# A change to a kernel

A Trainium2 kernel in raw Bass. Each change is traced through the code before it is run; then its result is given, and at the end why.

## The inputs

From the reference program:

~~~python
D_MODEL = 1024
BATCH = 1
SEQ = 512
DEPTH = 2
N_MIXERS = 3
N_A = len(range(0, DEPTH, N_MIXERS))
N_B = len(range(1, DEPTH, N_MIXERS))
N_C = len(range(2, DEPTH, N_MIXERS))
N_SUBLAYERS = 3
N_MOD = 3
CONV_WIDTH = 31
N_HEADS = 16
HEAD_DIM = D_MODEL // N_HEADS
Q_BLOCK = 128
POOL_WINDOWS = (2, 4, 8, 16)
POOL_GROUPS = len(POOL_WINDOWS)
POOL_GROUP_DIM = D_MODEL // POOL_GROUPS
D_FF = ((8 * D_MODEL // 3 + 127) // 128) * 128
EPS = 1e-6
kernel_name = "hybrid_conv_stickbreak_pool_macaron"
_drawn_inputs = setup_inputs
def setup_inputs(seed: int = 0) -> dict:
    key = jax.random.key(seed)
    ks = jax.random.split(key, 26)
    n = lambda k, shape, s: jax.random.normal(k, shape, jnp.float32) * s
    D, F, G = D_MODEL, D_FF, POOL_GROUP_DIM
    return {
        "x": n(ks[0], (BATCH, SEQ, D), 1.0),
        "c": n(ks[1], (BATCH, D), 1.0),
        "cond_w": n(ks[2], (D, D), D ** -0.5),
        "cond_b": n(ks[3], (D,), 0.02),
        "ada_w": n(ks[4], (DEPTH, D, N_SUBLAYERS * N_MOD * D), 0.1 * D ** -0.5),
        "ada_b": n(ks[5], (DEPTH, N_SUBLAYERS * N_MOD * D), 0.02),
        "norm_g": 1.0 + n(ks[6], (DEPTH, N_SUBLAYERS, D), 0.02),
        "ffn_w1": n(ks[7], (DEPTH, 2, D, F), D ** -0.5),
        "ffn_w3": n(ks[8], (DEPTH, 2, D, F), D ** -0.5),
        "ffn_w2": n(ks[9], (DEPTH, 2, F, D), F ** -0.5),
        "a_w_in": n(ks[10], (N_A, D, 2 * D), D ** -0.5),
        "a_b_in": n(ks[11], (N_A, 2 * D), 0.02),
        "a_dw": n(ks[12], (N_A, CONV_WIDTH, D), CONV_WIDTH ** -0.5),
        "a_dw_b": n(ks[13], (N_A, D), 0.02),
        "a_ln_g": 1.0 + n(ks[14], (N_A, D), 0.02),
        "a_ln_b": n(ks[15], (N_A, D), 0.02),
        "a_w_out": n(ks[16], (N_A, D, D), D ** -0.5),
        "a_b_out": n(ks[17], (N_A, D), 0.02),
        "b_w_qkv": n(ks[18], (N_B, D, 3 * D), D ** -0.5),
        "b_q_g": 1.0 + n(ks[19], (N_B, HEAD_DIM), 0.02),
        "b_k_g": 1.0 + n(ks[20], (N_B, HEAD_DIM), 0.02),
        "b_w_o": n(ks[21], (N_B, D, D), D ** -0.5),
        "p_w": n(ks[22], (N_C, POOL_GROUPS, G, G), G ** -0.5),
        "p_b": n(ks[23], (N_C, POOL_GROUPS, G), 0.02),
        "p_scale": 1.0 + n(ks[24], (N_C, D), 0.1),
    }
def setup_inputs(seed=0):
    import zlib
    import numpy as np
    out = dict(_drawn_inputs(seed))
    spreads = {}
    factors = {'cond_b': 8.0,
     'a_b_in': 4.394,
     'a_ln_g': 4.194,
     'a_ln_b': 4.71,
     'a_b_out': 2.816,
     'b_q_g': 8.0,
     'b_k_g': 22.63}
    for name, (base, spread) in spreads.items():
        noise = np.random.default_rng([zlib.crc32(name.encode()), seed]).standard_normal(out[name].shape)
        drawn = base * np.exp(spread * noise) if base else spread * noise
        out[name] = __import__('jax').numpy.asarray(drawn.astype(out[name].dtype))
    for name, factor in factors.items():
        out[name] = (out[name] * factor).astype(out[name].dtype)
    return out
~~~

## The kernel

This version passes the check below. Parts that the changes do not touch are left out, as marked.

~~~python
from contextlib import ExitStack
import numpy as np
import concourse.bass as bass
from concourse import mybir
F32 = mybir.dt.float32
F32R = mybir.dt.float32r
ALU = mybir.AluOpType
ACT = mybir.ActivationFunctionType
P = 128
S = 512
D = 1024
F = 2816
KD = D // P
KF = F // P
HF = KF // 2
W = 31
TP = [8] * 6 + [11, 16]
TG = [9] * 6 + [6, 3]
TV = [31 - p - g for p, g in zip(TP, TG)]
NPROD = 8
HEADS = 16
HD = D // HEADS
EPS = 1e-6
EXP_LN_SET = 6
NEG = -1.0e30
SLAB = KD * 2 * P
DOWN = HF * P
GW = 512
NFFN = 4
PIECE = [slice(512, 1280), slice(0, 512)]
QL = S + (S - P) + P + (S - 2 * P)
N_UP = [0, 50, 88, 142]
N_DOWN = [n + KF for n in N_UP]
N_CONV = N_DOWN[0] + 2 * KD
N_OUT = N_CONV + KD
N_QKV = N_DOWN[2] + 2 * KD
N_WO = N_QKV + 12
assert N_UP[1] == N_OUT + 4 and N_UP[2] == N_DOWN[1] + 2 * KD and N_UP[3] == N_WO + 4
VEC = {}
# ... lines 40 to 44 left out
NVEC = _at
START_ROWS = [6, 6, 6, 7, 7, 7]
STEP0 = sum(START_ROWS)
Q_FFN = [6, 20, 31]
Q_BODIES = [11, 11, 7, 0]
N_SPLIT = [0, 10, 20]
Q_DOWN = 17
def trunk(nc, x_in, up_in, down_in, mix_in, ada_in, vec_in, dw_in, con_in, ind_in, sel_in, out):
    ctx = ExitStack()
    with ctx:
        def sb(name, shape, dt=F32):
            return ctx.enter_context(nc.sbuf_tensor(name, shape, dt))
        def sem(name):
            return ctx.enter_context(nc.semaphore(name))
        x = sb("x", [P, KD, S])
        h_hi = sb("h_hi", [P, KD, S], F32R)
        h_lo = sb("h_lo", [P, KD, S], F32R)
        act_tmp = sb("act_tmp", [P, 2, S])
        with nc.sbuf_tensor("sq_tmp", [P, 2, S], F32) as sq_tmp:
# ... lines 64 to 85 left out
        wsp = [w0, None]
        with ExitStack() as scope:
            def ov(name, shape, dt=F32):
                return scope.enter_context(nc.sbuf_tensor(name, shape, dt))
# ... lines 90 to 103 left out
            v_odd = ov("v_odd", [P, S])
            v_pool = ov("v_pool", [P, 2, S])
            v_sum = ov("v_sum", [P, S])
            prod = ov("prod", [P, NPROD, S])
            taps_w = ov("taps_w", [P, 2, 2, max(TP) * P], F32R)
            dw = ov("dw", [P, KD, W])
            dw_hi = ov("dw_hi", [P, KD, W], F32R)
            dw_lo = ov("dw_lo", [P, KD, W])
        with ExitStack() as scope:
            sp_abs = ov("sp_abs", [P, 2, QL])
            sp_hi = ov("sp_hi", [P, QL], F32R)
            sp_lo = ov("sp_lo", [P, QL], F32R)
            a_hi = ov("a_hi", [P, QL], F32R)
            a_lo = ov("a_lo", [P, QL], F32R)
            ov("pad_c", [P, S])
            qk = ov("qk", [P, 2 * KD, S])
            v_hi = ov("v_hi", [P, 4, D], F32R)
            v_lo = ov("v_lo", [P, 4, D], F32R)
            qk_s = ov("qk_s", [P, 2, 4, S], F32R)
            con = ov("con", [P, 4, P], F32R)
            a_f = ov("a_f", [P, QL])
        with ExitStack() as scope:
            ov("pad_d", [P, 3 * SLAB])
            sel = ov("sel", [32, KD, P], F32R)
            ov("pad_e", [P, KD * P])
            ov("pad_f", [P, 2 * KD * S + 2 * 4 * D])
            y = ov("y", [32, 4, S])
            y_hi = ov("y_hi", [32, S], F32R)
            y_lo = ov("y_lo", [32, S], F32R)
            sel_f = ov("sel_f", [32, KD, P])
            ov("pad_g", [P, 4 * P])
            con_f = ov("con_f", [P, 4, P])
            ind = ov("ind", [P, KD, 32])
        ps = ctx.enter_context(nc.psum_tensor("ps", [P, 8, S], F32))
        pair = [[ps[:, 0, :], ps[:, 1, :]], [ps[:, 2, :], ps[:, 3, :]]]
        down_ps = [ps[:, 4, :], ps[:, 5, :]]
        row = ps[:, 6, :]
        ada_ps = ps[:, 7, 0:8]
        mean_row = ps[:, 7, :]
        zps = ps[:, :, :].rearrange("p b s -> p (b s)")
# ... lines 144 to 153 left out
        lo_done = sem("lo_done")
        slab_done = sem("slab_done")
        half_done = sem("half_done")
# ... lines 157 to 213 left out
        bc_done = sem("bc_done")
        qkn_done = sem("qkn_done")
# ... lines 216 to 218 left out
        z_done = sem("z_done")
        ln_step = sem("ln_step")
# ... lines 221 to 224 left out
        cum_done = sem("cum_done")
        a_done = sem("a_done")
        ahi_done = sem("ahi_done")
        alo_done = sem("alo_done")
        av_done = sem("av_done")
        ohi_done = sem("ohi_done")
        o_done = sem("o_done")
        block = ctx.enter_context(nc.Block())
        def vcol(name, i, n=1):
            return vec[:, VEC[name] + i:VEC[name] + i + n]
        def mod(layer, sub, which, i=0, n=KD):
            at = ((layer * 3 + sub) * 3 + which) * KD + i
            return mods[:, at:at + n]
        def f32(ap):
            return ap.bitcast(F32)
        def z_of(t, p):
            base = 3 * S * (t % 2)
            return zps[:, base + PIECE[p].start:base + PIECE[p].stop]
        def pool_steps(c, j):
            return sum(TG[:c]) - c + max(1, j)
        def h_parts(m):
            return 4 * m + (4 if m > 2 else 0)
        def h_odd_parts(m):
            return 4 * m - (4 if m > 2 else 0)
        def ss_steps(m):
            return 6 * m - (3 if m > 2 else 0)
        def t_buf(c):
            return (sq_tmp if c % 4 >= 2 else act_tmp)[:, c % 2, :]
        @block.sync
        def _(sp):
            def load(n, src, cols=SLAB):
                if n >= 2:
                    sp.wait_ge(lo_done, n - 1)
                sp.dma_start(raw[n % 2][:, 0:cols], src).then_inc(raw_s[n % 2], 16)
            def load_ada(a):
                sp.wait_ge(ada_step, 4 * a + (STEP0 - 48))
                sp.dma_start(ada_raw[:, :, :].rearrange("p k n -> p (k n)"), ada_in[a, :, :]).then_inc(ada_s, 16)
            def up_loads(j, i, ada):
                for s in range(2):
                    sp.wait_ge(lo_done, N_UP[j] + 2 * i + s + 1)
                    sp.dma_start(raw[s][:, :], up_in[KF * j + 2 * i + 2 + s, :, :]).then_inc(raw_s[s], 16)
                    if ada:
                        load_ada(2 * (Q_FFN[j] + i) + s)
            def ffn_loads(j):
# ... lines 269 to 279 left out
                for lo_i, hi_i in ((1, 7), (7, KD)) if j == 0 else ((1, KD),):
                    with sp.Fori(lo_i, hi_i) as i:
                        for s in range(2):
                            sp.wait_ge(lo_done, N_DOWN[j] + 2 * i - 1 + s)
                            sp.dma_start(raw[s][:, 0:DOWN], down_in[2 * KD * j + 2 * i + s, :, :]) \
                                .then_inc(raw_s[s], 16)
                        if hi_i == 7:
                            load_ada(2 * Q_DOWN - 1 + i)
            sp.dma_start(vec[:, :], vec_in).then_inc(vec_s, 16)
            sp.dma_start(ident[:, :], con_in[:, 0, :]).then_inc(vec_s, 16)
            for a in range(12):
                g = a // 2 - 3
                if a >= 6:
                    sp.wait_ge(ada_step, sum(START_ROWS[:g]) + (START_ROWS[g] if a % 2 else 4))
                if a >= 6 and a % 2:
                    sp.wait_ge(start_pe, g + 1)
                sp.dma_start(stage[a % 6][:, :, :].rearrange("p k n -> p (k n)"), ada_in[a, :, :]) \
                    .then_inc(stage_s[a % 6], 16)
                if a == 5:
                    for i in range(2):
                        sp.dma_start(x[:, 4 * i:4 * i + 4, :], x_in[:, 4 * i:4 * i + 4, :]).then_inc(x_in_s[i], 16)
            for s in range(2):
                load(N_UP[0] + s, up_in[s, :, :])
            ffn_loads(0)
            for c in range(KD):
                load(N_CONV + c, mix_in[c, :, :])
                if c == 1:
                    sp.wait_ge(x_done, KD)
                    sp.dma_start(dw[:, :, :], dw_in).then_inc(dw_s, 16)
            for i in range(4):
                load(N_OUT + i, mix_in[8 + i, :, :])
# ... lines 311 to 315 left out
            ffn_loads(2)
            for s in range(12):
                load(N_QKV + s, mix_in[12 + s, :, :])
                if s == 1:
                    sp.wait_ge(x_done, 4 * KD)
                    sp.dma_start(con_f[:, :, :], con_in).then_inc(con_s, 16)
                    sp.dma_start(ind[:, :, :], ind_in).then_inc(con_s, 16)
                    sp.dma_start(sel_f[:, :, :], sel_in).then_inc(con_s, 16)
            load(N_WO, mix_in[24, :, :])
            sp.wait_ge(av_done, HEADS)
            for i in range(1, 4):
                load(N_WO + i, mix_in[24 + i, :, :])
            for s in range(2):
                load(N_UP[3] + s, up_in[3 * KF + s, :, :])
            ffn_loads(3)
            for d in range(KD):
                sp.wait_ge(x_done, 5 * KD + d + 1)
                sp.dma_start(out[:, d, :], x[:, d, :]).then_inc(out_s, 16)
            sp.wait_ge(out_s, 16 * KD)
        @block.gpsimd
        def _(pool):
            pool.memset(eps_col, EPS).then_inc(ones_done, 1)
            pool.memset(ones[:, :], 1.0).then_inc(ones_done, 1)
            def squares(m, c):
                if c == 0 or c == KD - 1:
                    return
                pool.wait_ge(sq_done, KD * m + c + 1)
                if c > 1:
                    pool.wait_ge(ss_step, ss_steps(m) + c - 1)
                a = sq_tmp[:, 0, :] if c == 1 else ss[:, :]
                pool.tensor_tensor(ss[:, :], a, sq_tmp[:, c % 2, :], ALU.add).then_inc(ss_step, 1)
            def h_odds(m):
                for c in range(1, KD, 2):
                    pool.wait_ge(hhi_done, KD * m + c + 1)
                    pool.tensor_tensor(h_lo[:, c, :], t_buf(c), f32(h_hi[:, c, :]), ALU.subtract) \
                        .then_inc(h_odd_done, 1)
            def acc_lows(j, n):
                with pool.Fori(0, n) as i:
                    pool.wait_ge(acch_done, i + (N_SPLIT[j] + 1))
                    pool.tensor_tensor(acc_lo, ada_acc[:, :], f32(acc_hi), ALU.subtract).then_inc(accl_done, 1)
# ... lines 356 to 362 left out
            def v_add(c):
                pool.wait_ge(v_done, c + 1)
                if c > 1:
                    pool.wait_ge(vsum_step, c - 1)
                a = v[:, 0, :] if c == 1 else v_sum[:, :]
                pool.tensor_tensor(v_sum[:, :], a, v[:, c, :], ALU.add).then_inc(vsum_step, 1)
            pool.wait_ge(dws_done, 2)
            def tap_matrices(c):
                if c >= 2:
                    pool.wait_ge(tapp_done, c - 1)
                for part, weight in ((0, f32(dw_hi[:, c, W - TP[c]:])), (1, dw_lo[:, c, W - TP[c]:])):
                    pool.tensor_tensor(
                        taps_w[:, c % 2, part, 0:TP[c] * P].rearrange("p (t m) -> p t m", t=TP[c]),
                        ident[:, :].rearrange("p (t m) -> p t m", t=1).broadcast_to((P, TP[c], P)),
                        weight.rearrange("p (t m) -> p t m", m=1).broadcast_to((P, TP[c], P)),
                        ALU.mult).then_inc(tapw_done, 1)
# ... lines 379 to 406 left out
            def sp_low(t):
                pool.wait_ge(sphi_done, 2 * t + 1)
                if t >= 1:
                    pool.wait_ge(cum_done, 2 * t)
                pool.tensor_tensor(sp_lo[:, PIECE[0]], sp_abs[:, t % 2, PIECE[0]], f32(sp_hi[:, PIECE[0]]),
                                   ALU.subtract).then_inc(splo_b_done, 1)
            def a_low(t):
                pool.wait_ge(ahi_done, t + 1)
                if t >= 1:
                    pool.wait_ge(av_done, t)
                pool.tensor_tensor(a_lo[:, :], a_f[:, :], f32(a_hi[:, :]), ALU.subtract).then_inc(alo_done, 1)
# ... lines 418 to 426 left out
        def _(act):
            def hi(n, cols=SLAB):
                act.wait_ge(raw_s[n % 2], 16 * (n // 2 + 1))
                if n >= 2:
                    act.wait_ge(slab_done, n - 1)
                act.activation(wsp[n % 2][:, 0, 0:cols], raw[n % 2][:, 0:cols], ACT.Copy).then_inc(hi_done, 1)
            def square(m, c, src, ready, value):
                act.wait_ge(ready, value)
                if m == 2:
                    act.activation(prod[:, c, :], src, ACT.Square).then_inc(sq_done, 1)
                    return
                if c >= 2:
                    act.wait_ge(ss_step, ss_steps(m) + max(1, c - 2))
                act.activation(sq_tmp[:, c % 2, :], src, ACT.Square).then_inc(sq_done, 1)
            def table():
                act.wait_ge(ones_done, 2)
                act.activation(st[:, 20:21], ones[:, 0:1], ACT.Sqrt)
            def root(m):
                act.wait_ge(stat_done, m + 1)
                act.activation(st[:, 4:8], row[:, 0:4], ACT.Sqrt, bias=eps_col, scale=1.0 / D) \
                    .then_inc(sqrt_done, 1)
            def h_his(m, layer, sub):
                for c in range(KD):
                    act.wait_ge(t_done, KD * m + c + 1)
                    shift = mod(layer, sub, 0, c, 1)
                    if c % 2:
                        act.activation(t_buf(c), t_buf(c), ACT.Identity, bias=shift).then_inc(hsum_done, 1)
                        act.wait_ge(hsum_done, h_odd_parts(m) + c // 2 + 1)
                        act.activation(h_hi[:, c, :], t_buf(c), ACT.Copy).then_inc(hhi_done, 1)
                    else:
                        act.activation(h_hi[:, c, :], t_buf(c), ACT.Identity, bias=shift).then_inc(hhi_done, 1)
            def up_step(j, i, s, split=True, ada=False):
                n = N_UP[j] + 2 * i + s
                if ada and s == 0:
                    act.wait_ge(ada_step, 8 * (Q_FFN[j] + i) + (STEP0 - 48))
                    act.activation(acc_hi, ada_acc[:, :], ACT.Copy).then_inc(acch_done, 1)
                act.wait_ge(slab_done, n + 1)
                act.activation(act_tmp[:, s, :], pair[s][0], ACT.Silu).then_inc(silu_done, 1)
                act.wait_ge(g_full, KF * j + 2 * i + s + 1)
                act.activation(g_hi[:, 2 * i + s, :], act_tmp[:, s, :], ACT.Copy).then_inc(ghi_done, 1)
                if split:
                    act.wait_ge(raw_s[s], 16 * (N_UP[j] // 2 + 2) + 16 * i)
                    act.activation(wsp[s][:, 0, :], raw[s][:, :], ACT.Copy).then_inc(hi_done, 1)
# ... lines 470 to 539 left out
            def out_steps(n0, m, nxt):
                for i in range(4):
                    if i < 2:
                        hi(n0 + i + 2)
                    elif i == 2:
                        hi(nxt)
                    for d in (2 * i, 2 * i + 1):
                        square(m, d, x[:, d, :], x_done, KD * (m - 2) + d + 1)
                hi(nxt + 1)
# ... lines 549 to 558 left out
            def y_root(g):
                act.wait_ge(yv_done, g + 1)
                act.activation(y[:, 1, :], y[:, 0, :], ACT.Sqrt).then_inc(ysq_done, 1)
            for s in range(12):
# ... lines 563 to 570 left out
                else:
                    act.wait_ge(slab_done, N_QKV + s + 1)
                    for b in range(2):
                        act.activation(v_hi[:, 2 * b:2 * b + 2, 256 * (s - 8):256 * (s - 7)],
# ... lines 575 to 580 left out
            def o_high(t):
                act.wait_ge(av_done, t + 1)
                q = slice(HD * (t % 2), HD * (t % 2) + HD)
                act.activation(h_hi[q, t // 2, :], ps[q, 6 + t % 2, :], ACT.Copy).then_inc(ohi_done, 1)
            def weights(t):
                for p in range(2):
                    act.wait_ge(cum_done, 2 * t + p + 1)
                    if t >= 1 and p == 0:
                        act.wait_ge(ahi_done, t)
                        act.wait_ge(alo_done, t)
                    act.activation(a_f[:, PIECE[p]], z_of(t, p), ACT.Exp).then_inc(a_done, 1)
            act.add_instruction(mybir.InstLoadActFuncSet(
                name=nc.get_next_instruction_name(), engine=mybir.EngineType.Activation, act_func_set_id=EXP_LN_SET))
            for t in range(HEADS):
                if t == 0:
                    act.wait_ge(slab_done, N_QKV + 12)
                for p in range(2):
                    w = sp_abs[:, t % 2, PIECE[p]]
                    act.wait_ge(z_done, 2 * t + p + 1)
                    if t >= 2:
                        act.wait_ge((splo_b_done, splo_a_done)[p], t - 1)
                    act.activation(w, z_of(t, p), ACT.Abs).then_inc(ln_step, 1)
                    act.wait_ge(ln_step, 6 * t + 3 * p + 1)
                    act.activation(w, w, ACT.Exp, scale=-1.0).then_inc(ln_step, 1)
                    act.wait_ge(ln_step, 6 * t + 3 * p + 2)
                    act.activation(w, w, ACT.Ln, bias=ones[:, 0:1]).then_inc(ln_step, 1)
                if t >= 1:
                    weights(t - 1)
                if t >= 2:
                    o_high(t - 2)
            weights(HEADS - 1)
            o_high(HEADS - 2)
            o_high(HEADS - 1)
            hi(N_WO + 1)
            table()
            out_steps(N_WO, 6, N_UP[3])
            root(6)
            h_his(6, 1, 2)
            ffn(3, None, None, last=True)
        @block.vector
        def _(dve):
            def lo(n, cols=SLAB):
                dve.wait_ge(hi_done, n + 1)
                dve.tensor_tensor(wsp[n % 2][:, 1, 0:cols], raw[n % 2][:, 0:cols], f32(wsp[n % 2][:, 0, 0:cols]), ALU.subtract) \
                    .then_inc(lo_done, 1)
            def ada_half(q, s, buf, acc, rows=4):
                for k in range(rows):
                    a = (sum(START_ROWS[:q]) if isinstance(q, int) and q < 6 else 8 * q + (STEP0 - 48)) + 4 * s + k
                    col = 4 * s + k
                    w = e_col[:, col:col + 1] if not isinstance(q, int) or q >= 2 else vcol("c", col)
                    if s == 0 and k == 0:
                        dve.tensor_scalar(acc, buf[:, k, :], w, None, ALU.mult).then_inc(ada_step, 1)
                    else:
                        dve.wait_ge(ada_step, a)
                        dve.scalar_tensor_tensor(out=acc, in0=buf[:, k, :], scalar=w, in1=acc, op0=ALU.mult,
                                                 op1=ALU.add).then_inc(ada_step, 1)
            def ada_take(q):
                dve.wait_ge(ada_sum, q + 1)
                if isinstance(q, int) and q < 2:
                    dst, b = e_pre[:, 4 * q:4 * q + 4], vcol("cond_b", 4 * q, 4)
                else:
                    dst = mods[:, :].rearrange("p (g n) -> p g n", n=4)[:, q - 2, :]
                    b = vcol("ada_b", 0, 144).rearrange("p (g n) -> p g n", n=4)[:, q - 2, :]
                dve.tensor_tensor(dst, ada_ps.rearrange("p (n b) -> p n b", b=2)[:, :, 0], b, ALU.add).then_inc(mod_done, 1)
            def factor(m):
                vv, sd, y0, y1 = st[:, 0:4], st[:, 4:8], st[:, 8:12], st[:, 16:20]
                dve.wait_ge(sqrt_done, m + 1)
                dve.tensor_scalar(vv, row[:, 0:4], 1.0 / D, EPS, ALU.mult, ALU.add).then_inc(vec_step, 1)
                dve.reciprocal(y0, sd).then_inc(vec_step, 1)
                dve.wait_ge(vec_step, 4 * m + 2)
                dve.tensor_tensor(y1, y0, y0, ALU.mult).then_inc(vec_step, 1)
                dve.wait_ge(vec_step, 4 * m + 3)
                dve.scalar_tensor_tensor(out=y1, in0=y1, scalar=-0.5, in1=vv, op0=ALU.mult, op1=ALU.mult) \
# ... lines 654 to 689 left out
            def gate(layer, sub, k, factor_):
                dve.wait_ge(mod_done, 2 + 18 * layer + 6 * sub + 6)
                dve.tensor_scalar(gt[:, :], mod(layer, sub, 2), 1.0, factor_, ALU.add, ALU.mult).then_inc(gate_done, 1)
                dve.wait_ge(gate_done, k)
            def x_add(d, src):
                dve.scalar_tensor_tensor(out=x[:, d, :], in0=src, scalar=gt[:, d:d + 1], in1=x[:, d, :],
                                         op0=ALU.mult, op1=ALU.add).then_inc(x_done, 1)
# ... lines 697 to 799 left out
            def combine(c):
                dve.wait_ge(tapp_done, c + 1)
                dve.wait_ge(vodd_done, c + 1)
                dve.tensor_tensor(v[:, c, :], v[:, c, :], down_ps[c % 2], ALU.add).then_inc(comb_step, 1)
                dve.wait_ge(comb_step, c + 1)
                dve.wait_ge(pool_step, pool_steps(c, TG[c] - 1))
                dve.tensor_tensor(v[:, c, :], v[:, c, :], v_pool[:, c % 2, :], ALU.add).then_inc(v_done, 1)
# ... lines 807 to 856 left out
            for i in range(4):
# ... lines 858 to 861 left out
                for b in range(2):
                    if b == 0 and i >= 1:
                        dve.wait_ge(half_done, i)
                    else:
                        dve.wait_ge(slab_done, N_OUT + i + 1)
                    x_add(2 * i + b, pair[i % 2][b])
            h_lows(3, 0, 2)
# ... lines 869 to 878 left out
            def head_factors(g):
                dve.wait_ge(ind_done, KD * (g + 1))
                dve.tensor_scalar(y[:, 0, :], ps[0:32, 6 + g, :], 1.0 / HD, EPS, ALU.mult, ALU.add).then_inc(yv_done, 1)
                dve.wait_ge(ysq_done, g + 1)
                dve.reciprocal(y[:, 2, :], y[:, 1, :]).then_inc(yn_step, 1)
                dve.wait_ge(yn_step, 4 * g + 1)
                dve.tensor_tensor(y[:, 3, :], y[:, 2, :], y[:, 2, :], ALU.mult).then_inc(yn_step, 1)
                dve.wait_ge(yn_step, 4 * g + 2)
                dve.scalar_tensor_tensor(out=y[:, 3, :], in0=y[:, 3, :], scalar=-0.5, in1=y[:, 0, :], op0=ALU.mult,
                                         op1=ALU.mult).then_inc(yn_step, 1)
                dve.wait_ge(yn_step, 4 * g + 3)
                dve.scalar_tensor_tensor(out=y[:, 3, :], in0=y[:, 3, :], scalar=1.5, in1=y[:, 2, :], op0=ALU.add,
                                         op1=ALU.mult).then_inc(yn_step, 1)
                dve.wait_ge(yn_step, 4 * g + 4)
                if g == 1:
                    dve.wait_ge(bc_done, KD)
                dve.tensor_copy(y_hi[:, :], y[:, 3, :]).then_inc(y_done, 1)
                dve.wait_ge(y_done, 2 * g + 1)
                dve.tensor_tensor(y_lo[:, :], y[:, 3, :], f32(y_hi[:, :]), ALU.subtract).then_inc(y_done, 1)
            def normalise(b):
                dve.wait_ge(bc_done, b + 1)
                dve.scalar_tensor_tensor(out=qk[:, b, :], in0=qk[:, b, :], scalar=vcol("qk_g", b // KD),
                                         in1=down_ps[b % 2], op0=ALU.mult, op1=ALU.mult).then_inc(qkn_done, 1)
            for s in range(12):
                n = N_QKV + s
                dve.wait_ge(slab_done, n + 1)
                if s < 8:
                    for b in range(2):
                        dve.tensor_copy(qk[:, 2 * s + b, :], pair[s % 2][b]).then_inc(qk_done, 1)
                else:
                    for b in range(2):
                        dve.wait_ge(vhi_done, 2 * (s - 8) + b + 1)
                        at = (slice(None), slice(2 * b, 2 * b + 2), slice(256 * (s - 8), 256 * (s - 7)))
                        dve.tensor_tensor(v_lo[at], pair[s % 2][b].rearrange("p (c n) -> p c n", c=2),
                                          f32(v_hi[at]), ALU.subtract).then_inc(vlo_done, 1)
                if s < 11:
                    lo(n + 2)
                if s == 4:
                    head_factors(0)
                if s == 8:
                    normalise(6)
                    normalise(7)
                    head_factors(1)
                elif s >= 5:
                    for b in range(2 * (s - 5), 2 * (s - 5) + 2 if s < 11 else 16):
                        normalise(b)
            def split_qk(c):
                b = c % 2
                if c >= 2:
                    dve.wait_ge(z_done, 4 * c - 4)
                if c == 0:
                    dve.wait_ge(qkn_done, 16)
                dve.tensor_scalar(qk_s[:, b, 0, :], qk[:, c, :], HD ** -0.5, None, ALU.mult).then_inc(qks_step, 1)
                dve.tensor_copy(qk_s[:, b, 2, :], qk[:, KD + c, :]).then_inc(qks_step, 1)
                dve.wait_ge(qks_step, 4 * c + 1)
                dve.scalar_tensor_tensor(out=qk_s[:, b, 1, :], in0=qk[:, c, :], scalar=HD ** -0.5,
                                         in1=f32(qk_s[:, b, 0, :]), op0=ALU.mult, op1=ALU.subtract) \
                    .then_inc(qks_step, 1)
                dve.wait_ge(qks_step, 4 * c + 2)
                dve.tensor_tensor(qk_s[:, b, 3, :], qk[:, KD + c, :], f32(qk_s[:, b, 2, :]), ALU.subtract) \
                    .then_inc(qks_step, 1)
            def softplus(t, p):
                w = sp_abs[:, t % 2, PIECE[p]]
                dve.wait_ge(ln_step, 6 * t + 3 * p + 3)
                dve.scalar_tensor_tensor(out=w, in0=z_of(t, p), scalar=0.0, in1=w, op0=ALU.max, op1=ALU.add) \
                    .then_inc(sp_done, 1)
                dve.wait_ge(sp_done, 2 * t + p + 1)
                if t >= 1:
                    dve.wait_ge(cum_done, 2 * t)
                dve.tensor_copy(sp_hi[:, PIECE[p]], w).then_inc(sphi_done, 1)
                if p == 1:
                    dve.wait_ge(sphi_done, 2 * t + 2)
                    dve.tensor_tensor(sp_lo[:, PIECE[1]], w, f32(sp_hi[:, PIECE[1]]), ALU.subtract) \
                        .then_inc(splo_a_done, 1)
            def a_high(t):
                dve.wait_ge(a_done, 2 * t + 2)
                if t >= 1:
                    dve.wait_ge(av_done, t)
                dve.tensor_copy(a_hi[:, :], a_f[:, :]).then_inc(ahi_done, 1)
            def o_low(t):
                q = slice(HD * (t % 2), HD * (t % 2) + HD)
                dve.wait_ge(ohi_done, t + 1)
                dve.tensor_tensor(h_lo[q, t // 2, :], ps[q, 6 + t % 2, :], f32(h_hi[q, t // 2, :]), ALU.subtract) \
                    .then_inc(o_done, 1)
            split_qk(0)
            for t in range(HEADS):
                softplus(t, 0)
                softplus(t, 1)
                if t >= 1:
                    a_high(t - 1)
                if t >= 2:
                    o_low(t - 2)
                if t % 2 == 0 and t // 2 + 1 < KD:
                    split_qk(t // 2 + 1)
            a_high(HEADS - 1)
            o_low(HEADS - 2)
            o_low(HEADS - 1)
            gate(1, 1, 5, 1.0)
            lo(N_WO + 1)
            for i in range(4):
                if i < 2:
                    lo(N_WO + i + 2)
                elif i == 2:
                    lo(N_UP[3])
                for b in range(2):
                    if b == 0:
                        dve.wait_ge(half_done, 3 + i + 1)
                    else:
                        dve.wait_ge(slab_done, N_WO + i + 1)
                    x_add(2 * i + b, pair[i % 2][b])
            h_lows(6, 1, 2)
            lo(N_UP[3] + 1)
            ffn(3, 6, 1, 2, None, last=True)
        @block.tensor
        def _(pe):
            def triple(dst, a_hi_, a_lo_, b_hi_, b_lo_, start, stop):
                pe.matmul(dst, a_hi_, b_hi_, start=start, stop=False, skip_group_check=True)
                pe.matmul(dst, a_hi_, b_lo_, start=False, stop=False, skip_group_check=True)
                return pe.matmul(dst, a_lo_, b_hi_, start=False, stop=stop, skip_group_check=True)
# ... lines 998 to 1021 left out
            def two_chunks_in_turn(slot, banks):
                w = wsp[slot]
                for b in range(2):
                    for k in range(KD):
                        at = slice((2 * k + b) * P, (2 * k + b + 1) * P)
                        last = triple(banks[b], w[:, 0, at], w[:, 1, at], h_hi[:, k, :], h_lo[:, k, :],
                                      k == 0, k == KD - 1)
                    last.then_inc((half_done, slab_done)[b], 1)
            def stats(m):
                sums(m)
                spread(m)
            def sums(m):
                def add(src, first, sem_):
                    for c in range(4):
                        last = pe.matmul(row[:, c:c + 1], src[:, c * P:(c + 1) * P], ones[:, 0:1],
                                         start=(first and c == 0), stop=(not first or m == 2), skip_group_check=True)
                    if sem_ is not None:
                        last.then_inc(sem_, 1)
# ... lines 1040 to 1047 left out
            def spread(m):
                pe.wait_ge(rdiag_done, 2 * m + 1)
                pe.matmul(row, ones_r[:, :], fac_hi, start=True, stop=False)
                pe.wait_ge(rdiag_done, 2 * m + 2)
                pe.matmul(row, ones_r[:, :], fac_lo, start=False, stop=True).then_inc(row_done, 1)
            def ada_reduce(q, acc):
                pe.wait_ge(ada_step, 8 * q + (STEP0 - 40))
                for c in range(4):
                    last = pe.matmul(ada_ps[:, 2 * c:2 * c + 1], acc[:, c * P:(c + 1) * P], ones[:, 0:1], start=True, stop=True)
                last.then_inc(ada_sum, 1)
            def ada_reduce_split(n):
                pe.wait_ge(accl_done, n)
                for c in range(4):
                    at = slice(c * P, (c + 1) * P)
                    pe.matmul(ada_ps[:, 2 * c:2 * c + 2], acc_hi[:, at], ones_r[:, 0:2], start=True, stop=False)
                    last = pe.matmul(ada_ps[:, 2 * c:2 * c + 2], acc_lo[:, at], ones_r[:, 0:2], start=False, stop=True)
                last.then_inc(ada_sum, 1)
# ... lines 1065 to 1084 left out
            def up_step(j, i, s, m, ada):
                pe.wait_ge(lo_done, N_UP[j] + 2 * i + s + 1)
                reduce_ = (lambda: ada_reduce_split(N_SPLIT[j] + i)) if ada and s == 1 else None
                two_chunks(s, pair[s], m, reduce_).then_inc(slab_done, 1)
# ... lines 1089 to 1125 left out
            def conv_in(c):
                pe.wait_ge(lo_done, N_CONV + c + 1)
                if c >= 2:
                    pe.wait_ge(u_done, c - 1)
                two_chunks(c % 2, pair[c % 2], 1 if c == 0 else None).then_inc(slab_done, 1)
            def conv_taps(c):
                pe.wait_ge(tapw_done, 2 * c + 2)
                pe.wait_ge(ulo_done, c + 1)
                if c >= 2:
                    pe.wait_ge(v_done, c - 1)
                w = taps_w[:, c % 2, :, :]
                for t in range(TP[c]):
                    at = slice(t * P, (t + 1) * P)
                    u0 = W - TP[c] + t
                    last = triple(down_ps[c % 2], w[:, 0, at], w[:, 1, at], u_hi[:, c % 2, u0:u0 + S],
                                  u_lo[:, c % 2, u0:u0 + S], t == 0, t == TP[c] - 1)
                last.then_inc(tapp_done, 1)
# ... lines 1143 to 1149 left out
            pe.wait_ge(v_done, KD)
            pe.matmul(mean_row, ones[:, :], v[:, KD - 1, :], start=False, stop=True).then_inc(mean_done, 1)
            stats(2)
            for i in range(4):
                pe.wait_ge(lo_done, N_OUT + i + 1)
                if i >= 2:
                    pe.wait_ge(x_done, KD + 2 * (i - 1))
                if i == 0:
                    two_chunks(0, pair[0], 2).then_inc(slab_done, 1)
                else:
                    two_chunks_in_turn(i % 2, pair[i % 2])
# ... lines 1161 to 1163 left out
            ffn(2, 4)
            stats(5)
            def head_sums(c):
                pe.wait_ge(con_s, 48)
                pe.wait_ge(qksq_done, c + 1)
                pe.matmul(ps[0:32, 6 + c // KD, :], ind[:, c % KD, :], sq_tmp[:, c % 2, :], start=(c % KD == 0),
                          stop=(c % KD == KD - 1)).then_inc(ind_done, 1)
            def head_spread(b):
                pe.wait_ge(y_done, 2 * (b // KD) + 2)
                if b >= 2:
                    pe.wait_ge(qkn_done, b - 1)
                w = sel[:, b % KD, :]
                pe.matmul(down_ps[b % 2], w, y_hi[:, :], start=True, stop=False)
                pe.matmul(down_ps[b % 2], w, y_lo[:, :], start=False, stop=True).then_inc(bc_done, 1)
            for s in range(12):
                n = N_QKV + s
                pe.wait_ge(lo_done, n + 1)
                if s < 8:
                    two_chunks(s % 2, pair[s % 2], 5 if s == 0 else None).then_inc(slab_done, 1)
                else:
                    w = wsp[s % 2]
                    for c in range(4):
                        dst = pair[s % 2][c // 2][:, 256 * (c % 2):256 * (c % 2) + 256]
                        for k in range(KD):
                            at = slice(2 * P * k, 2 * P * (k + 1))
                            cols = slice(P * c, P * (c + 1))
                            last = triple(dst, h_hi[:, k, cols], h_lo[:, k, cols], w[:, 0, at], w[:, 1, at],
                                          k == 0, k == KD - 1)
                    last.then_inc(slab_done, 1)
                if 1 <= s <= 8:
                    head_sums(2 * s - 2)
                    head_sums(2 * s - 1)
                if s >= 5:
                    for b in range(2 * (s - 5), 2 * (s - 5) + 2 if s < 11 else 16):
                        head_spread(b)
            at_key = [0, S, 2 * S, 2 * S - P]
            def span(base, c, q0):
                return slice(base + at_key[c] + q0 - P * c, base + at_key[c] + S - P * c)
            def logits(t):
                base = 3 * S * (t % 2)
                c2, half = t // 2, t % 2
                rows = slice(HD * half, HD * half + HD)
                pe.wait_ge(qks_step, 4 * c2 + 4)
                if t == 0:
                    pe.wait_ge(conr_done, 2)
                    pe.wait_ge(vlo_done, 8)
                for p, blocks in enumerate(((1, 3, 2), (0,))):
                    if t >= 2:
                        pe.wait_ge(a_done, 2 * (t - 2) + p + 1)
                    for c in blocks:
                        pe.matmul(zps[:, base + at_key[c]:base + at_key[c] + P], con[:, 0, :], con[:, 1, :],
                                  start=(c != 3), stop=False, skip_group_check=True)
                    for c in blocks:
                        keys = slice(P * c, P * (c + 1))
                        seen = slice(P * c, S)
                        last = triple(zps[:, span(base, c, P * c)], qk_s[rows, c2 % 2, 2, keys],
                                      qk_s[rows, c2 % 2, 3, keys], qk_s[rows, c2 % 2, 0, seen],
                                      qk_s[rows, c2 % 2, 1, seen], False, False)
                    last.then_inc(z_done, 1)
            def suffix(t):
                base = 3 * S * (t % 2)
                for p, blocks in enumerate(((1, 2, 3), (0,))):
                    for part in (sp_hi, sp_lo):
                        if part is sp_hi:
                            pe.wait_ge(sphi_done, 2 * t + p + 1)
                        else:
                            pe.wait_ge((splo_b_done, splo_a_done)[p], t + 1)
                        for c in blocks:
                            for later in range(c, 4):
                                last = pe.matmul(zps[:, span(base, c, P * later)],
                                                 con[:, 2 if later == c else 3, :],
                                                 part[:, span(0, later, P * later)],
                                                 start=False, stop=(part is sp_lo), skip_group_check=True)
                    last.then_inc(cum_done, 1)
            def values(t):
                c2 = t // 2
                cols = slice(P * c2, P * (c2 + 1))
                pe.wait_ge(ahi_done, t + 1)
                pe.wait_ge(alo_done, t + 1)
                if t >= 2:
                    pe.wait_ge(o_done, t - 1)
                for c in range(4):
                    last = triple(ps[:, 6 + t % 2, P * c:S], v_hi[:, c, cols], v_lo[:, c, cols],
                                  a_hi[:, span(0, c, P * c)], a_lo[:, span(0, c, P * c)], c == 0, c == 3)
                last.then_inc(av_done, 1)
            logits(0)
            for t in range(HEADS):
                if t + 1 < HEADS:
                    logits(t + 1)
                suffix(t)
                if t >= 1:
                    values(t - 1)
            values(HEADS - 1)
            pe.wait_ge(o_done, HEADS)
            for i in range(4):
                pe.wait_ge(lo_done, N_WO + i + 1)
                if i >= 2:
                    pe.wait_ge(x_done, 4 * KD + 2 * (i - 1))
                two_chunks_in_turn(i % 2, pair[i % 2])
            stats(6)
            ffn(3, 6)
def kernel(**inputs):
    import concourse.bacc as bacc
    from concourse.bass_utils import run_bass_kernel_spmd
    a = {k: np.asarray(v) for k, v in inputs.items()}
    def cols(v):
        return np.ascontiguousarray(v.reshape(-1, P).T)
    def slabs(w, rows, width):
        w = w.reshape(-1, w.shape[-2] // (rows * P), rows, P, w.shape[-1] // width, width)
        return w.transpose(0, 4, 1, 3, 2, 5).reshape(-1, P, rows * width)
# ... lines 1274 to 1291 left out
    sel = np.zeros((32, KD, P))
# ... lines 1293 to 1298 left out
    for name, v in (("x_t", x_t), ("up", up), ("down", down), ("mix", mix), ("ada", ada), ("vec", vec), ("dw", dw),
# ... lines 1300 to 1302 left out
        args.append(nc.dram_tensor(name + "_d", v.shape, F32, kind="ExternalInput").ap())
    out = nc.dram_tensor("out_t", (P, KD, S), F32, kind="ExternalOutput").ap()
# ... lines 1305 to 1309 left out
~~~

## The check

Each version is built for the chip and then run in the instruction-level simulator with its race detector on. The run must end, and the outputs must be finite and agree with the reference within bounds. A version can fail by a data race, a semaphore race, a deadlock, NaN or inf, wrong values, a read of memory that it has not written, or a refusal by the build. The simulator fills memory that was never written with NaN and refuses most reads of bytes that still belong to an earlier tile. The race detector takes semaphore waits and drains, with what follows from them, as order. Queue order serves between TensorE's matmuls and transposes, except in the row-tile case below; on another engine it does not order a compute instruction's write after an earlier compute instruction's read, whatever the distance. It also counts as data races, when nothing orders them, two engines on one PSUM bank and 32-partition quadrant, reads included; two matmuls from different row tiles of one tiling mode into one bank and quadrant; and two Pool instructions in which different Q7 cores both read or both write the same 16 partitions, the cores being counted from each operand's start partition. A wait on an engine's compute instruction covers its earlier compute instructions. Most reads of SBUF or PSUM bytes last written under another tensor's name are refused, padding included.

## Change 1, to the kernel above

~~~diff
--- before.py
+++ after.py
@@ -110,28 +110,25 @@
             dw_hi = ov("dw_hi", [P, KD, W], F32R)
             dw_lo = ov("dw_lo", [P, KD, W])
         with ExitStack() as scope:
+            qk_s = ov("qk_s", [P, 2, 4, S], F32R)
+            sp_hi = ov("sp_hi", [P, QL], F32R)
+            ov("pad_c", [P, 3 * SLAB - 2 * 4 * S - QL])
             sp_abs = ov("sp_abs", [P, 2, QL])
-            sp_hi = ov("sp_hi", [P, QL], F32R)
             sp_lo = ov("sp_lo", [P, QL], F32R)
             a_hi = ov("a_hi", [P, QL], F32R)
             a_lo = ov("a_lo", [P, QL], F32R)
-            ov("pad_c", [P, S])
+            a_f = ov("a_f", [P, QL])
             qk = ov("qk", [P, 2 * KD, S])
             v_hi = ov("v_hi", [P, 4, D], F32R)
             v_lo = ov("v_lo", [P, 4, D], F32R)
-            qk_s = ov("qk_s", [P, 2, 4, S], F32R)
             con = ov("con", [P, 4, P], F32R)
-            a_f = ov("a_f", [P, QL])
         with ExitStack() as scope:
             ov("pad_d", [P, 3 * SLAB])
             sel = ov("sel", [32, KD, P], F32R)
-            ov("pad_e", [P, KD * P])
-            ov("pad_f", [P, 2 * KD * S + 2 * 4 * D])
             y = ov("y", [32, 4, S])
             y_hi = ov("y_hi", [32, S], F32R)
             y_lo = ov("y_lo", [32, S], F32R)
             sel_f = ov("sel_f", [32, KD, P])
-            ov("pad_g", [P, 4 * P])
             con_f = ov("con_f", [P, 4, P])
             ind = ov("ind", [P, KD, 32])
         ps = ctx.enter_context(nc.psum_tensor("ps", [P, 8, S], F32))
@@ -240,6 +237,8 @@
         def z_of(t, p):
             base = 3 * S * (t % 2)
             return zps[:, base + PIECE[p].start:base + PIECE[p].stop]
+        def spread_bank(b):
+            return down_ps[b % 2] if b < KD or b >= 14 else ps[:, 6 + b % 2, :]
         def pool_steps(c, j):
             return sum(TG[:c]) - c + max(1, j)
         def h_parts(m):
@@ -322,7 +321,7 @@
                     sp.dma_start(ind[:, :, :], ind_in).then_inc(con_s, 16)
                     sp.dma_start(sel_f[:, :, :], sel_in).then_inc(con_s, 16)
             load(N_WO, mix_in[24, :, :])
-            sp.wait_ge(av_done, HEADS)
+            sp.wait_ge(cum_done, 2 * HEADS)
             for i in range(1, 4):
                 load(N_WO + i, mix_in[24 + i, :, :])
             for s in range(2):
@@ -593,7 +592,7 @@
                 name=nc.get_next_instruction_name(), engine=mybir.EngineType.Activation, act_func_set_id=EXP_LN_SET))
             for t in range(HEADS):
                 if t == 0:
-                    act.wait_ge(slab_done, N_QKV + 12)
+                    act.wait_ge(bc_done, 2 * KD)
                 for p in range(2):
                     w = sp_abs[:, t % 2, PIECE[p]]
                     act.wait_ge(z_done, 2 * t + p + 1)
@@ -610,8 +609,8 @@
                     o_high(t - 2)
             weights(HEADS - 1)
             o_high(HEADS - 2)
+            hi(N_WO + 1)
             o_high(HEADS - 1)
-            hi(N_WO + 1)
             table()
             out_steps(N_WO, 6, N_UP[3])
             root(6)
@@ -898,7 +897,7 @@
             def normalise(b):
                 dve.wait_ge(bc_done, b + 1)
                 dve.scalar_tensor_tensor(out=qk[:, b, :], in0=qk[:, b, :], scalar=vcol("qk_g", b // KD),
-                                         in1=down_ps[b % 2], op0=ALU.mult, op1=ALU.mult).then_inc(qkn_done, 1)
+                                         in1=spread_bank(b), op0=ALU.mult, op1=ALU.mult).then_inc(qkn_done, 1)
             for s in range(12):
                 n = N_QKV + s
                 dve.wait_ge(slab_done, n + 1)
@@ -916,18 +915,16 @@
                 if s == 4:
                     head_factors(0)
                 if s == 8:
-                    normalise(6)
-                    normalise(7)
                     head_factors(1)
-                elif s >= 5:
-                    for b in range(2 * (s - 5), 2 * (s - 5) + 2 if s < 11 else 16):
+                if s >= 5:
+                    for b in range(2 * (s - 5), 2 * (s - 5) + 2):
                         normalise(b)
             def split_qk(c):
                 b = c % 2
                 if c >= 2:
                     dve.wait_ge(z_done, 4 * c - 4)
-                if c == 0:
-                    dve.wait_ge(qkn_done, 16)
+                if c <= 1:
+                    dve.wait_ge(qkn_done, (KD + 1, 2 * KD)[c])
                 dve.tensor_scalar(qk_s[:, b, 0, :], qk[:, c, :], HD ** -0.5, None, ALU.mult).then_inc(qks_step, 1)
                 dve.tensor_copy(qk_s[:, b, 2, :], qk[:, KD + c, :]).then_inc(qks_step, 1)
                 dve.wait_ge(qks_step, 4 * c + 1)
@@ -961,6 +958,8 @@
                 dve.tensor_tensor(h_lo[q, t // 2, :], ps[q, 6 + t % 2, :], f32(h_hi[q, t // 2, :]), ALU.subtract) \
                     .then_inc(o_done, 1)
             split_qk(0)
+            normalise(14)
+            normalise(15)
             for t in range(HEADS):
                 softplus(t, 0)
                 softplus(t, 1)
@@ -972,17 +971,17 @@
                     split_qk(t // 2 + 1)
             a_high(HEADS - 1)
             o_low(HEADS - 2)
+            lo(N_WO + 1)
             o_low(HEADS - 1)
             gate(1, 1, 5, 1.0)
-            lo(N_WO + 1)
             for i in range(4):
                 if i < 2:
                     lo(N_WO + i + 2)
                 elif i == 2:
                     lo(N_UP[3])
                 for b in range(2):
-                    if b == 0:
-                        dve.wait_ge(half_done, 3 + i + 1)
+                    if b == 0 and i >= 1:
+                        dve.wait_ge(half_done, 3 + i)
                     else:
                         dve.wait_ge(slab_done, N_WO + i + 1)
                     x_add(2 * i + b, pair[i % 2][b])
@@ -1170,11 +1169,11 @@
                           stop=(c % KD == KD - 1)).then_inc(ind_done, 1)
             def head_spread(b):
                 pe.wait_ge(y_done, 2 * (b // KD) + 2)
-                if b >= 2:
+                if 2 <= b < 14:
                     pe.wait_ge(qkn_done, b - 1)
                 w = sel[:, b % KD, :]
-                pe.matmul(down_ps[b % 2], w, y_hi[:, :], start=True, stop=False)
-                pe.matmul(down_ps[b % 2], w, y_lo[:, :], start=False, stop=True).then_inc(bc_done, 1)
+                pe.matmul(spread_bank(b), w, y_hi[:, :], start=True, stop=False)
+                pe.matmul(spread_bank(b), w, y_lo[:, :], start=False, stop=True).then_inc(bc_done, 1)
             for s in range(12):
                 n = N_QKV + s
                 pe.wait_ge(lo_done, n + 1)
@@ -1194,7 +1193,7 @@
                     head_sums(2 * s - 2)
                     head_sums(2 * s - 1)
                 if s >= 5:
-                    for b in range(2 * (s - 5), 2 * (s - 5) + 2 if s < 11 else 16):
+                    for b in range(2 * (s - 5), 2 * (s - 5) + 2):
                         head_spread(b)
             at_key = [0, S, 2 * S, 2 * S - P]
             def span(base, c, q0):
@@ -1204,6 +1203,8 @@
                 c2, half = t // 2, t % 2
                 rows = slice(HD * half, HD * half + HD)
                 pe.wait_ge(qks_step, 4 * c2 + 4)
+                if t == 1:
+                    pe.wait_ge(qkn_done, 2 * KD)
                 if t == 0:
                     pe.wait_ge(conr_done, 2)
                     pe.wait_ge(vlo_done, 8)
@@ -1246,6 +1247,8 @@
                     last = triple(ps[:, 6 + t % 2, P * c:S], v_hi[:, c, cols], v_lo[:, c, cols],
                                   a_hi[:, span(0, c, P * c)], a_lo[:, span(0, c, P * c)], c == 0, c == 3)
                 last.then_inc(av_done, 1)
+            head_spread(14)
+            head_spread(15)
             logits(0)
             for t in range(HEADS):
                 if t + 1 < HEADS:
@@ -1253,9 +1256,18 @@
                 suffix(t)
                 if t >= 1:
                     values(t - 1)
-            values(HEADS - 1)
-            pe.wait_ge(o_done, HEADS)
-            for i in range(4):
+            pe.wait_ge(lo_done, N_WO + 1)
+            pe.wait_ge(a_done, 2 * (HEADS - 1))
+            for k in range(KD):
+                if k == KD - 1:
+                    values(HEADS - 1)
+                pe.wait_ge(o_done, 2 * k + 2)
+                for b in range(2):
+                    at = slice((2 * k + b) * P, (2 * k + b + 1) * P)
+                    last = triple(pair[0][b], wsp[0][:, 0, at], wsp[0][:, 1, at], h_hi[:, k, :], h_lo[:, k, :],
+                                  k == 0, k == KD - 1)
+            last.then_inc(slab_done, 1)
+            for i in range(1, 4):
                 pe.wait_ge(lo_done, N_WO + i + 1)
                 if i >= 2:
                     pe.wait_ge(x_done, 4 * KD + 2 * (i - 1))
~~~

### Trace

1. Hunks in order.
 - Overlay scopes: `qk_s`, `sp_hi` move to the front, `sp_abs`, `sp_lo`, `a_*` go behind `3 * SLAB`; `pad_e`, `pad_f`, `pad_g` go.
 - `spread_bank(b)`: banks 6/7 for b = 8..13, else `down_ps` (4/5).
 - SP: the N_WO+1 load waits `cum_done` 32 in place of `av_done` 16.
 - ACT: the t=0 wait becomes `bc_done` 16; `hi(N_WO + 1)` comes before `o_high(15)`.
 - DVE: `normalise` uses the new bank; `head_factors(1)` precedes normalise 6 and 7; 14 and 15 follow `split_qk(0)`, whose wait is now 9, with 16 for c=1; `lo(N_WO + 1)` precedes `o_low(15)`; `half_done` waits are renumbered.
 - PE: head_spread 14 and 15 precede logits(0); logits(1) waits `qkn_done` 16; the first output slab runs k by k around values(15).

2. Layout in fp32 columns, QL = 512+384+128+256 = 1280, SLAB = 2048. New attention scope: qk_s 0–4096, sp_hi 4096–5376, pad 768 to 6144, sp_abs to 8704, sp_lo to 9984, a_hi to 11264, a_lo to 12544, a_f to 13824, qk to 22016, v_hi to 26112, v_lo to 30208, con to 30720. Old end: 30464, so growth is 1 KiB per partition in one of several overlaid scopes. The conv scope is partly unprinted, so the maximum cannot be formed. Third scope: sel 6144–7168, y to 9216, y_hi to 9728, y_lo to 10240, sel_f to 11264, con_f to 11776, ind to 12032. None of it touches qk, v or con.

3. Can ACT write sp_abs while sel or y is read? sp_abs covers sel and most of y. `act.wait_ge(bc_done, 2 * KD)` is met by head_spread(15), the last reader of sel, y_hi and y_lo. Its `y_done` 4 wait follows the final y reads on DVE, and those follow ACT's square root. Closed. sp_lo is written after `sphi_done`, which descends from the same ACT work. a_hi over sel_f and y_lo, and a_lo over con_f and ind, come later still, after `a_done` and the PE's `conr_done` wait. The unprinted conversion lines are not guessed at.

4. Do the front 6144 columns still hold live weights? `pad_d` marks 3*SLAB there, which fits slot 1's split pair plus raw[1]; their declarations are unprinted. Slab N_QKV+11 = 137 is odd, slot 1. DVE passed `slab_done` 138 at s=11 before split_qk(0) writes qk_s, and PE waited `lo_done` 138 before that slab. That covers PE's reads, DVE's own subtraction and, through `hi_done`, ACT's read. sp_hi is written later on DVE.

5. Do the con_f, sel_f and ind loads land on FFN data? They wait `x_done` 32, after the third FFN's last x_add and therefore after its down matmuls. That orders the new addresses too.

6. Reload of slot 1: N_WO = 138, so load 139 goes to raw[1]. `cum_done` 32 means suffix(15) is finished, so PE's sp_hi reads and the earlier logits reads of qk_s are over; Pool and DVE reads of sp_hi precede the `splo` waits within suffix. Remaining a_hi, a_lo and v readers lie past column 6144. hi(139) waits for that DMA and `slab_done` 138, lo(139) waits `hi_done` 140. Both rewrite the slot under its own name.

7. Spread banks. Sums use bank 6 (g=0) and 7 (g=1). Spread 8 overwrites bank 6 after `y_done` 4, which follows DVE's reads of both banks. b=9 takes bank 7; b=10 waits `qkn_done` 9, so normalise(8) has read bank 6; b=13 waits 12, so normalise(11) has read 7. b=14 goes to bank 4, last read by normalise(6), and the earlier wait for 12 covers it; b=15 likewise. The Trainium skill makes two engines on one bank and quadrant a collision, so the next writers matter: logits(0) uses banks 0–2 only, logits(1) uses 3–5 and has `pe.wait_ge(qkn_done, 2 * KD)`. values(0) on bank 6 follows it.

8. Can the reordering at s=8 block? head_factors(1) waits `ind_done` 16 and `bc_done` 8. PE issues sums 14 and 15, then spreads 6 and 7, which need `qkn_done` 5 and 6; normalise 0..5 ran at s=5..7. No cycle. At s=9 spread 8 needs `y_done` 4 and `qkn_done` 7, both obtainable from DVE at s=8. Normalise still increments in order 0..15.

9. split_qk(0) reads qk[:,0] and qk[:,8]; a count of 9 includes normalise(8). split_qk(1) reads chunks 1 and 9 and waits 16, covering every later chunk as well. Normalise 14 needs `bc_done` 15 from PE, which does not need DVE's split for that spread. Closed.

10. Output slab 0. PE waits `lo_done` 139, satisfied by lo(N_WO) issued at s=10, and `a_done` 30, the end of weights(14). pair[0] is banks 0 and 1, last holding z of head 14 (base 0); head 15 is in banks 3–5. DVE's reads for head 14 precede its suffix. For k=0 the wait is `o_done` 2, for k=3 it is 8, for k=6 it is 14, reached by o_low(13) at DVE's t=15. Then values(15) writes bank 7, with `o_done` 14 covering head 13's readers; k=7 waits 16. The open accumulations are in different banks, so `start` in one does not clear another's bits.

11. Is there a tail cycle? ACT: weights(15), o_high(14), hi(139), o_high(15). DVE: a_high(15), o_low(14), lo(139), o_low(15). hi(139) depends on a load gated by `cum_done` 32, already issued by PE before the k loop. values(15) needs a_high(15) and Pool's a_low(15), neither behind hi(139). No cycle. Slot 0's next write, hi(140), waits `slab_done` 139, set by the k loop's last matmul.

12. Counts: `half_done` is 3 after the conv output, now 4, 5, 6 for i=1..3; DVE waits 3+i, and i=0 uses `slab_done` 139. pair[1] at i=1 uses banks 2 and 3; values(15)'s `ahi_done` 16 follows `a_done` 32, so ACT's reads are done, and softplus reads are earlier. Uses of `half_done` in unprinted ffn lines are not guessed at.

13. Coverage under names: both PIECE slices fill all 1280 columns of sp_abs, sp_hi, sp_lo and a_f before full reads, and a_hi and a_lo are written whole. New operands are the PSUM input of normalise (one PSUM tensor) and matmul outputs of 512 columns, all legal.

14. The forecast is a pass. The riskiest new access is qk_s and sp_hi over weight slot 1, closed by DVE's `slab_done` 138 wait going in and SP's `cum_done` 32 coming out. The residue is the unprinted scope contents and the 1 KiB growth.

Verdict before the run: it passes the check (chance of passing: 86 in 100).

### Result

The version passed the check.

## Why change 1 passed

A near version failed with a data race:

~~~text
RaceCondition: Single-core race (core 0)
READ(sel) without proper synchronization with prior op WRITE(sp_abs) which is Activation instruction #542, but this READ is only synchronized with Activation instructions through #541.
Prior Instruction I-2074 : ACT Activation wait:S[z_done]>=1 out=[dt.float32@sp_abs_set+512:[[2560, 128], [1, 768]]] in=[dt.float32@ps_set+512:[[4096, 128], [1, 768]], 0, 1, 0] func=ActivationFunctionType.Abs  update:S[ln_step]++1
[cut]
~~~

From that version to this one:

~~~diff
--- before.py
+++ after.py
@@ -239,5 +239,5 @@
             return zps[:, base + PIECE[p].start:base + PIECE[p].stop]
         def spread_bank(b):
-            return down_ps[b % 2] if b < KD else ps[:, 6 + b % 2, :]
+            return down_ps[b % 2] if b < KD or b >= 14 else ps[:, 6 + b % 2, :]
         def pool_steps(c, j):
             return sum(TG[:c]) - c + max(1, j)
@@ -593,5 +593,5 @@
             for t in range(HEADS):
                 if t == 0:
-                    act.wait_ge(slab_done, N_QKV + 12)
+                    act.wait_ge(bc_done, 2 * KD)
                 for p in range(2):
                     w = sp_abs[:, t % 2, PIECE[p]]
@@ -1170,5 +1170,5 @@
             def head_spread(b):
                 pe.wait_ge(y_done, 2 * (b // KD) + 2)
-                if b >= 2:
+                if 2 <= b < 14:
                     pe.wait_ge(qkn_done, b - 1)
                 w = sel[:, b % KD, :]
@@ -1204,4 +1204,6 @@
                 rows = slice(HD * half, HD * half + HD)
                 pe.wait_ge(qks_step, 4 * c2 + 4)
+                if t == 1:
+                    pe.wait_ge(qkn_done, 2 * KD)
                 if t == 0:
                     pe.wait_ge(conr_done, 2)
@@ -1240,6 +1242,4 @@
                 pe.wait_ge(ahi_done, t + 1)
                 pe.wait_ge(alo_done, t + 1)
-                if t == 0:
-                    pe.wait_ge(qkn_done, 2 * KD)
                 if t >= 2:
                     pe.wait_ge(o_done, t - 1)
@@ -1248,11 +1248,10 @@
                                   a_hi[:, span(0, c, P * c)], a_lo[:, span(0, c, P * c)], c == 0, c == 3)
                 last.then_inc(av_done, 1)
+            head_spread(14)
+            head_spread(15)
             logits(0)
             for t in range(HEADS):
                 if t + 1 < HEADS:
                     logits(t + 1)
-                if t == 0:
-                    head_spread(14)
-                    head_spread(15)
                 suffix(t)
                 if t >= 1:
~~~

The easiest place to break is the new overlay. `sp_abs` now starts at column 6144, exactly where `sel` (6144–7168) starts in the other scope. Head 0's first ACT write, `sp_abs[:, 0, PIECE[0]]`, covers columns 6656–7424. `head_spread(14)` and `head_spread(15)` read `sel` at columns 6912–7040 and 7040–7168.

In the near version those two spreads stood after `logits(t + 1)`, while ACT waited only `slab_done` and then `z_done` 1, which `logits(0)` raises. So ACT could write `sp_abs` before PE read `sel`. The message names that pair: READ(sel) against WRITE(sp_abs), an Abs with `wait:S[z_done]>=1` and 768 columns at offset 512. That the read belongs to spread 14 or 15 follows from the order of the code; the message does not print it.

Here both spreads precede `logits(0)`, and ACT has `act.wait_ge(bc_done, 2 * KD)`, which counts all sixteen spreads. By the check's stated rule a wait on an engine's compute instruction covers its earlier compute instructions, so the `z_done` wait now covers the reads too. Neither repair has been tried alone (not run).

On a chip. No chip run of this version is shown, and a pass in the simulator leaves that open.

The trace in hindsight. The forecast was right. Step 3 decided it: `sp_abs` lies over `sel`, head_spread(15) is the last reader, and the `bc_done` 16 wait closes it. It did not mention that the moved spreads also place those reads before `z_done`. Step 14 names another access as riskiest, `qk_s` and `sp_hi` over slot 1; the near version broke at `sel` instead, a place step 3 had already closed. 

Steps 2, 3, 4 and 12 leaned on unprinted lines: the conv scope size, the conversions, the slot 1 declarations and other uses of `half_done`. The pass shows that the build fits and that the checker finds no fault there.

To carry over. When an overlay moves one engine's buffer onto another engine's operand, list that operand's last reader and check that waits or drains order the first writer after it, as where the writer's wait counts it, counts a later compute instruction of the reading engine, or descends from a wait that does.
